# Reordering the seven-product paired FFN tiles: product order, PSUM read-outs, weight splits, sums and activation splits across PE, ACT, DVE and SP

A Trainium2 kernel in raw Bass, reviewed for correctness before it was run.

## The reference

~~~python
import math
import jax, jax.numpy as jnp
from jax import lax
import numpy as np
D_MODEL = 1024
BATCH = 1
SEQ = 512
DEPTH = 1
DEC_BATCH = 8
DEC_SEQ = 4
PAST_LEN = 1024
PAGE_SIZE = 128
D_CONV = D_MODEL // 2
CONV_GROUPS = 8
CONV_W = 3
N_HEADS = 4
HEAD_DK = 64
HEAD_DV = 2 * HEAD_DK
D_ATTN = N_HEADS * HEAD_DV
D_MIX = D_CONV + D_ATTN
D_IN = 3 * D_CONV + 3 * D_ATTN
N_MEM = 256
MEM_HEADS = 4
MEM_DH = D_MODEL // MEM_HEADS
D_FF = 2816
FFN_W = 3
REL_BUCKETS = 32
REL_MAX_EXACT = 16
REL_MAX_DIST = 128
Q_BLOCK = 128
EPS = 1e-6
NEG = -1e30
kernel_name = "hymba_conv_diffattn_decoder_step"
def rmsnorm(x, w):
    xf = x.astype(jnp.float32)
    y = xf * lax.rsqrt(jnp.mean(xf * xf, axis=-1, keepdims=True) + EPS)
    return (y * w.astype(jnp.float32)).astype(x.dtype)
def causal_dwconv(x, prefix, w, b):
    width = w.shape[0]
    t = x.shape[1]
    xp = jnp.concatenate([prefix.astype(x.dtype), x], axis=1)
    y = b
    for j in range(width):
        y = y + w[j] * xp[:, j:j + t]
    return y, xp[:, -(width - 1):]
def t5_bucket(rel):
    n = jnp.maximum(rel, 0)
    nf = jnp.maximum(n, 1).astype(jnp.float32)
    large = REL_MAX_EXACT + (jnp.log(nf / REL_MAX_EXACT) / math.log(REL_MAX_DIST / REL_MAX_EXACT)
                             * (REL_BUCKETS - REL_MAX_EXACT)).astype(jnp.int32)
    large = jnp.minimum(large, REL_BUCKETS - 1)
    return jnp.where(n < REL_MAX_EXACT, n, large)
def diff_attn_core(q, k, v, q_pos, k_pos, rel_bias, lam):
    rel = q_pos[:, None] - k_pos[None, :]
    bias = rel_bias[t5_bucket(rel)].astype(jnp.float32)
    bias = jnp.where((rel >= 0)[..., None], bias, NEG)
    bias = jnp.transpose(bias, (2, 0, 1))[None, :, None]
    s = jnp.einsum('bqhcd,bkhcd->bhcqk', q, k).astype(jnp.float32) * (HEAD_DK ** -0.5) + bias
    p = jax.nn.softmax(s, axis=-1)
    a = p[:, :, 0] - lam * p[:, :, 1]
    return jnp.einsum('bhqk,bkhd->bqhd', a.astype(v.dtype), v)
def diff_attn_prompt(q, k, v, rel_bias, lam):
    b, s = q.shape[0], q.shape[1]
    nb = s // Q_BLOCK
    qb = jnp.transpose(q.reshape(b, nb, Q_BLOCK, N_HEADS, 2, HEAD_DK), (1, 0, 2, 3, 4, 5))
    k_pos = jnp.arange(s)
    def block(args):
        i, q_i = args
        q_pos = i * Q_BLOCK + jnp.arange(Q_BLOCK)
        return diff_attn_core(q_i, k, v, q_pos, k_pos, rel_bias, lam)
    out = lax.map(block, (jnp.arange(nb), qb))
    return jnp.transpose(out, (1, 0, 2, 3, 4)).reshape(b, s, N_HEADS, HEAD_DV)
def split_mix(z):
    o = [0, D_CONV, 2 * D_CONV, 3 * D_CONV, 3 * D_CONV + D_ATTN, 3 * D_CONV + 2 * D_ATTN, D_IN]
    return [z[..., o[i]:o[i + 1]] for i in range(6)]
def head_norm(o, w, lam_init):
    o = rmsnorm(o, w) * (1.0 - lam_init)
    return o.reshape(o.shape[0], o.shape[1], D_ATTN)
def memory_kv(mem, norm_mem_w, w_ckv):
    kv = rmsnorm(mem, norm_mem_w) @ w_ckv
    b, m = mem.shape[0], mem.shape[1]
    return (kv[..., :D_MODEL].reshape(b, m, MEM_HEADS, MEM_DH),
            kv[..., D_MODEL:].reshape(b, m, MEM_HEADS, MEM_DH))
def cross_attn(h, mk, mv, w_cq, w_co):
    b, t = h.shape[0], h.shape[1]
    q = (h @ w_cq).reshape(b, t, MEM_HEADS, MEM_DH)
    s = jnp.einsum('bqhd,bkhd->bhqk', q, mk).astype(jnp.float32) * (MEM_DH ** -0.5)
    p = jax.nn.softmax(s, axis=-1)
    o = jnp.einsum('bhqk,bkhd->bqhd', p.astype(mv.dtype), mv).reshape(b, t, D_MODEL)
    return o @ w_co
def conv_ffn(h, prefix, w_up, conv_w, conv_b, w_down):
    up = h @ w_up
    c, new_state = causal_dwconv(up, prefix, conv_w, conv_b)
    g, u = c[..., :D_FF], c[..., D_FF:]
    return (jax.nn.silu(g) * u) @ w_down, new_state
def setup_inputs(seed: int = 0) -> dict:
    key = jax.random.key(seed)
    ks = jax.random.split(key, 40)
    n_pages = PAST_LEN // PAGE_SIZE
    n_used = DEC_BATCH * n_pages
    n_phys = n_used + n_used // 4
    f32 = jnp.float32
    def nrm(k, shape, scale=1.0):
        return jax.random.normal(k, shape, f32) * scale
    page_table = jax.random.permutation(ks[0], n_phys)[:n_used].reshape(DEC_BATCH, n_pages).astype(jnp.int32)
    return {
        "x_prompt": nrm(ks[1], (BATCH, SEQ, D_MODEL)),
        "x_sample": nrm(ks[2], (DEC_BATCH, DEC_SEQ, D_MODEL)),
        "mem_prompt": nrm(ks[3], (BATCH, N_MEM, D_MODEL)),
        "cache_k": nrm(ks[4], (DEPTH, n_phys, PAGE_SIZE, N_HEADS, 2 * HEAD_DK)),
        "cache_v": nrm(ks[5], (DEPTH, n_phys, PAGE_SIZE, N_HEADS, HEAD_DV)),
        "page_table": page_table,
        "state_conv_mix": nrm(ks[6], (DEPTH, DEC_BATCH, CONV_W - 1, D_CONV)),
        "state_conv_ffn": nrm(ks[7], (DEPTH, DEC_BATCH, FFN_W - 1, 2 * D_FF)),
        "cache_mem_k": nrm(ks[8], (DEPTH, DEC_BATCH, N_MEM, MEM_HEADS, MEM_DH)),
        "cache_mem_v": nrm(ks[9], (DEPTH, DEC_BATCH, N_MEM, MEM_HEADS, MEM_DH)),
        "rel_bias": nrm(ks[10], (REL_BUCKETS, N_HEADS), 0.5),
        "norm_mix_w": 1.0 + nrm(ks[11], (DEPTH, D_MODEL), 0.02),
        "w_in": nrm(ks[12], (DEPTH, D_MODEL, D_IN), D_MODEL ** -0.5),
        "conv_mix_w": nrm(ks[13], (DEPTH, CONV_W, D_CONV), CONV_W ** -0.5),
        "conv_mix_b": nrm(ks[14], (DEPTH, D_CONV), 0.02),
        "lambda_q1": nrm(ks[15], (DEPTH, HEAD_DK), 0.1),
        "lambda_k1": nrm(ks[16], (DEPTH, HEAD_DK), 0.1),
        "lambda_q2": nrm(ks[17], (DEPTH, HEAD_DK), 0.1),
        "lambda_k2": nrm(ks[18], (DEPTH, HEAD_DK), 0.1),
        "subln_w": 1.0 + nrm(ks[19], (DEPTH, HEAD_DV), 0.02),
        "w_out": nrm(ks[20], (DEPTH, D_MIX, D_MODEL), D_MIX ** -0.5),
        "norm_cross_w": 1.0 + nrm(ks[21], (DEPTH, D_MODEL), 0.02),
        "norm_mem_w": 1.0 + nrm(ks[22], (DEPTH, D_MODEL), 0.02),
        "w_cq": nrm(ks[23], (DEPTH, D_MODEL, D_MODEL), D_MODEL ** -0.5),
        "w_ckv": nrm(ks[24], (DEPTH, D_MODEL, 2 * D_MODEL), D_MODEL ** -0.5),
        "w_co": nrm(ks[25], (DEPTH, D_MODEL, D_MODEL), D_MODEL ** -0.5),
        "norm_ffn_w": 1.0 + nrm(ks[26], (DEPTH, D_MODEL), 0.02),
        "w_up": nrm(ks[27], (DEPTH, D_MODEL, 2 * D_FF), D_MODEL ** -0.5),
        "conv_ffn_w": nrm(ks[28], (DEPTH, FFN_W, 2 * D_FF), FFN_W ** -0.5),
        "conv_ffn_b": nrm(ks[29], (DEPTH, 2 * D_FF), 0.02),
        "w_down": nrm(ks[30], (DEPTH, D_FF, D_MODEL), D_FF ** -0.5),
        "norm_final_w": 1.0 + nrm(ks[31], (D_MODEL,), 0.02),
    }
def reference(x_prompt, x_sample, mem_prompt, cache_k, cache_v, page_table, state_conv_mix,
              state_conv_ffn, cache_mem_k, cache_mem_v, rel_bias, norm_mix_w, w_in, conv_mix_w,
              conv_mix_b, lambda_q1, lambda_k1, lambda_q2, lambda_k2, subln_w, w_out,
              norm_cross_w, norm_mem_w, w_cq, w_ckv, w_co, norm_ffn_w, w_up, conv_ffn_w,
              conv_ffn_b, w_down, norm_final_w):
    n_pages = PAST_LEN // PAGE_SIZE
    bp, sp = x_prompt.shape[0], x_prompt.shape[1]
    bs, ts = x_sample.shape[0], x_sample.shape[1]
    xp, xs = x_prompt, x_sample
    kp_l, vp_l, ks_l, vs_l = [], [], [], []
    cmp_l, cms_l, cfp_l, cfs_l, mkp_l, mvp_l = [], [], [], [], [], []
    for l in range(DEPTH):
        lam_init = 0.8 - 0.6 * math.exp(-0.3 * l)
        lam = (jnp.exp(jnp.sum(lambda_q1[l].astype(jnp.float32) * lambda_k1[l].astype(jnp.float32)))
               - jnp.exp(jnp.sum(lambda_q2[l].astype(jnp.float32) * lambda_k2[l].astype(jnp.float32)))
               + lam_init)
        gbp, gcp, up_, qp, kp, vp = split_mix(rmsnorm(xp, norm_mix_w[l]) @ w_in[l])
        gbs, gcs, us, qs, kn, vn = split_mix(rmsnorm(xs, norm_mix_w[l]) @ w_in[l])
        pre_p = gcp * up_
        cp, conv_mix_p = causal_dwconv(pre_p, jnp.zeros((bp, CONV_W - 1, D_CONV), pre_p.dtype),
                                       conv_mix_w[l], conv_mix_b[l])
        yconv_p = gbp * cp
        cs, conv_mix_s = causal_dwconv(gcs * us, state_conv_mix[l], conv_mix_w[l], conv_mix_b[l])
        yconv_s = gbs * cs
        qp5 = qp.reshape(bp, sp, N_HEADS, 2, HEAD_DK)
        kp4 = kp.reshape(bp, sp, N_HEADS, 2 * HEAD_DK)
        vp4 = vp.reshape(bp, sp, N_HEADS, HEAD_DV)
        op = diff_attn_prompt(qp5, kp4.reshape(bp, sp, N_HEADS, 2, HEAD_DK), vp4, rel_bias, lam)
        yattn_p = head_norm(op, subln_w[l], lam_init)
        qs5 = qs.reshape(bs, ts, N_HEADS, 2, HEAD_DK)
        kn4 = kn.reshape(bs, ts, N_HEADS, 2 * HEAD_DK)
        vn4 = vn.reshape(bs, ts, N_HEADS, HEAD_DV)
        k_past = cache_k[l][page_table].reshape(bs, n_pages * PAGE_SIZE, N_HEADS, 2 * HEAD_DK)
        v_past = cache_v[l][page_table].reshape(bs, n_pages * PAGE_SIZE, N_HEADS, HEAD_DV)
        k_all = jnp.concatenate([k_past.astype(kn4.dtype), kn4], axis=1)
        v_all = jnp.concatenate([v_past.astype(vn4.dtype), vn4], axis=1)
        q_pos = PAST_LEN + jnp.arange(ts)
        k_pos = jnp.arange(PAST_LEN + ts)
        os_ = diff_attn_core(qs5, k_all.reshape(bs, PAST_LEN + ts, N_HEADS, 2, HEAD_DK), v_all,
                             q_pos, k_pos, rel_bias, lam)
        yattn_s = head_norm(os_, subln_w[l], lam_init)
        xp = xp + jnp.concatenate([yconv_p, yattn_p], axis=-1) @ w_out[l]
        xs = xs + jnp.concatenate([yconv_s, yattn_s], axis=-1) @ w_out[l]
        mkp, mvp = memory_kv(mem_prompt, norm_mem_w[l], w_ckv[l])
        xp = xp + cross_attn(rmsnorm(xp, norm_cross_w[l]), mkp, mvp, w_cq[l], w_co[l])
        xs = xs + cross_attn(rmsnorm(xs, norm_cross_w[l]), cache_mem_k[l].astype(xs.dtype),
                             cache_mem_v[l].astype(xs.dtype), w_cq[l], w_co[l])
        fp, conv_ffn_p = conv_ffn(rmsnorm(xp, norm_ffn_w[l]),
                                  jnp.zeros((bp, FFN_W - 1, 2 * D_FF), xp.dtype),
                                  w_up[l], conv_ffn_w[l], conv_ffn_b[l], w_down[l])
        fs, conv_ffn_s = conv_ffn(rmsnorm(xs, norm_ffn_w[l]), state_conv_ffn[l],
                                  w_up[l], conv_ffn_w[l], conv_ffn_b[l], w_down[l])
        xp = xp + fp
        xs = xs + fs
        kp_l.append(kp4); vp_l.append(vp4); ks_l.append(kn4); vs_l.append(vn4)
        cmp_l.append(conv_mix_p); cms_l.append(conv_mix_s)
        cfp_l.append(conv_ffn_p); cfs_l.append(conv_ffn_s)
        mkp_l.append(mkp); mvp_l.append(mvp)
    y_prompt = rmsnorm(xp, norm_final_w)
    y_sample = rmsnorm(xs, norm_final_w)
    return (y_prompt, y_sample, jnp.stack(kp_l), jnp.stack(vp_l), jnp.stack(ks_l), jnp.stack(vs_l),
            jnp.stack(cmp_l), jnp.stack(cms_l), jnp.stack(cfp_l), jnp.stack(cfs_l),
            jnp.stack(mkp_l), jnp.stack(mvp_l))
_drawn_inputs = setup_inputs
def setup_inputs(seed=0):
    import zlib
    import numpy as np
    out = dict(_drawn_inputs(seed))
    spreads = {}
    factors = {'conv_mix_b': 5.322,
     'lambda_k1': 2.876,
     'lambda_k2': 4.525,
     'subln_w': 6.432,
     'norm_cross_w': 8.0,
     'norm_mem_w': 2.821,
     'norm_ffn_w': 2.793,
     'conv_ffn_b': 4.885,
     'norm_final_w': 2.901}
    for name, (base, spread) in spreads.items():
        noise = np.random.default_rng([zlib.crc32(name.encode()), seed]).standard_normal(out[name].shape)
        drawn = base * np.exp(spread * noise) if base else spread * noise
        out[name] = __import__('jax').numpy.asarray(drawn.astype(out[name].dtype))
    for name, factor in factors.items():
        out[name] = (out[name] * factor).astype(out[name].dtype)
    return out
~~~

## The kernel before

This version passed the check below.

Parts that the change does not touch are left out, as marked.

~~~python
from contextlib import ExitStack
import numpy as np
import concourse.bass as bass
from concourse import mybir
F32 = mybir.dt.float32
F32R = mybir.dt.float32r
I32 = mybir.dt.int32
ALU = mybir.AluOpType
ACT = mybir.ActivationFunctionType
AX = mybir.AxisListType
P = 128
D_MODEL, SEQ, DEC_BATCH, DEC_SEQ, PAST, PAGE = 1024, 512, 8, 4, 1024, 128
D_CONV, HEADS, DK, DV, N_MEM, D_FF, BUCKETS = 512, 4, 64, 128, 256, 2816, 32
MEM_DH = D_MODEL // HEADS
EPS, NEG = 1e-6, -1e30
LAM_INIT = 0.2
KT = D_MODEL // P
CT = D_CONV // P
FT = D_FF // P
HALF_P, HALF_S = SEQ // 2, DEC_BATCH * DEC_SEQ // 2
HALF = HALF_P + HALF_S
TOK = 2 * HALF
BLOCK = [0, P, HALF + HALF_S, HALF + HALF_S + P]
NPAGES = PAST // PAGE
GROUPS, GB = 2, 4
SELF_UNITS = SEQ // P * HEADS
FFN_GROUPS = [range(0, 4), range(4, 8), range(8, 12), range(12, 16), range(16, 22)]
PAIRED = list(range(5, 20, 2))
DIST = 384
W_RING, W_HI_RING = 4, 3
C_PAGE_RING = 8
VEC_ROWS = 5 * KT + 3 * CT + CT + 1
V_MIX, V_CROSS, V_MEM, V_FFN, V_FINAL = 0, KT, 2 * KT, 3 * KT, 4 * KT
V_CW, V_CB, V_SUB = 5 * KT, 5 * KT + 3 * CT, 5 * KT + 4 * CT
# ... lines 35 to 52 left out
    return m
OUT_AND_KEYS = [("out", n) for n in range(5)]
OUT_AND_KEYS += [("mem", 0), ("out", 5), ("mem", 1), ("out", 6), ("mem", 2), ("out", 7)]
OUT_AND_KEYS += [("mem", n) for n in range(3, KT)]
LAST_DOWN = f"down{len(FFN_GROUPS) - 1}"
def make_ffn_order():
    order = []
    for g, group in enumerate(FFN_GROUPS):
        for j, i in enumerate(group):
            beside = [(f"down{g - 1}", "add", n) for n in (2 * j, 2 * j + 1)] if g and j < 4 else []
            if i in PAIRED:
                q = PAIRED.index(i)
                order += [("prod", q, r) for r in (1, 2, 5, 6)] + beside[:1]
                order += [("prod", q, r) for r in (3, 7)] + beside[1:] + [("prod", q, 4)]
            else:
                order += [("up", "gate", i), ("up", "up", i)] + beside
    return order + [(LAST_DOWN, "add", n) for n in range(KT)]
FFN_ORDER = make_ffn_order()
def make_tiles():
    tiles = []
    def add(phase, kind, i, weight, row0, rows, col):
        tiles.append(dict(phase=phase, kind=kind, i=i, weight=weight, row0=row0, kt=rows // P,
                          col=col, first=all(w["phase"] != phase for w in tiles), n=len(tiles)))
    for h in range(HEADS):
        add("in", "q", h, "w_in", 0, D_MODEL, 3 * D_CONV + h * P)
    for h in range(HEADS):
# ... lines 79 to 90 left out
    for n in range(KT):
        add("co", "add", n, "w_co", 0, D_MODEL, n * P)
    for phase, kind, i in FFN_ORDER:
        if phase == "prod":
            continue
        if phase == "up":
            add("up", kind, i, "w_up", 0, D_MODEL, i * P + (D_FF if kind == "up" else 0))
        else:
            group = FFN_GROUPS[int(phase[4:])]
            add(phase, "add", i, "w_down", group[0] * P, len(group) * P, i * P)
    return tiles
TILES = make_tiles()
TILE = {(t["phase"], t["kind"], t["i"]): t["n"] for t in TILES}
FIRST_BY_HALF, AFTER_IN = TILE["in", "gb", 0], TILE["out", "add", 0]
BY_HALF = range(FIRST_BY_HALF, AFTER_IN)
VALUES = range(TILE["mem", "value", 0], TILE["mem", "value", KT - 1] + 1)
FFN_FIRST = TILE[FFN_ORDER[0]]
PRODUCTS = [(q, r) for phase, q, r in FFN_ORDER if phase == "prod"]
BY_ACT, BY_DVE = (1, 5, 6, 4), (2, 3, 7)
def make_schedule():
    s = []
    def tile(phase, kind, i):
        s.append(("tile", TILE[phase, kind, i]))
    first, second, third = (TILE["in", "q", h] for h in range(3))
    s += [("apply", "in", 0)] + [("first_split", n, 0, 2) for n in (first, second, third)]
    s += [("part", n, 0) for n in (first, second, third)]
    for k in range(1, KT):
        s.append(("apply", "in", k))
        if k <= 3:
            s.append(("first_split", k - 1, 2, KT))
        s += [("part", n, k) for n in (first, second, third)[:3 if k < 4 else 2]]
# ... lines 122 to 235 left out
    for j in range(12):
# ... lines 237 to 248 left out
        else:
# ... lines 250 to 254 left out
            if j in scale:
                s.append(("cs_scale", scale[j]))
            s += fill + late[j]
            if j in (4, 8):
                s.append(("mv_split", j // 5))
# ... lines 260 to 262 left out
    for n in range(KT):
        tile("co", "add", n)
        if n:
            s += [("apply", "up", n - 1), ("squares", n - 1, "x")]
    s += [("apply", "up", KT - 1), ("squares", KT - 1, "x"), ("sum_split", "up")]
    def split_next(n):
        return [("w_hi", n + 2)] if n + 2 < len(TILES) else [], [("w_lo", n + 2)] if n + 2 < len(TILES) else []
    s.append(("pair_load", 0))
    at = 0
    for j, (phase, kind, n) in enumerate(FFN_ORDER):
        if phase == LAST_DOWN:
            break
        if phase == "prod":
            q, r, i = kind, n, PAIRED[kind]
            s.append(("prod", q, r))
            if r == 2:
                s.append(("pair_out", q, 1))
            if r == 5:
                s += [("pair_out", q, 2), ("pair_split", q, 1)]
            if r == 6:
                s.append(("pair_out", q, 5))
            if r == 7:
                s.append(("pair_out", q, 3))
            if r == 4:
                s += [("pair_out", q, 4), ("pair_load", q + 1), ("up_in", i, 1), ("taps", i, 1), ("gate", i), ("act", i)]
            continue
        f = TILE[phase, kind, n]
        hi, lo = split_next(f)
        s.append(("tile", f))
        if phase != "up":
            q = FFN_ORDER[j - 1][1] if FFN_ORDER[j - 1][0] == "prod" else None
            if q is None:
                s += hi + lo + [("add", f)]
                if FFN_ORDER[j - 1][0] == "up" and FFN_ORDER[j - 1][2] + 1 in PAIRED:
                    s.append(("pair_split", PAIRED.index(FFN_ORDER[j - 1][2] + 1), 2))
            elif FFN_ORDER[j - 1][2] == 6:
                s += hi + [("pair_out", q, 6)] + lo + [("add", f)]
            else:
                s += hi + [("pair_out", q, 7), ("up_in", PAIRED[q], 0)] + lo + [("taps", PAIRED[q], 0), ("add", f)]
            continue
        i, second = n, kind == "up"
        soon = PAIRED.index(i + 1) if i + 1 in PAIRED else None
        if not second and i == 0:
            s.append(("norm", "up"))
        s += hi + [("up_in", i, int(second))] + lo
        if not second and 0 < i <= 4:
            s.append(("blend_lo", i - 1))
        s.append(("taps", i, int(second)))
        if not second and soon is not None:
            s += [("sums", soon), ("pair_split", soon, 0)]
        if second:
            s.append(("gate", i))
            if i < 4:
                s.append(("blend", i))
            s.append(("act", i))
    s += [("half_tile", TILE[LAST_DOWN, "add", n]) for n in range(2)]
    for n in range(KT - 1):
        f = TILE[LAST_DOWN, "add", n]
        hi, lo = split_next(f)
        s += [("tile", f)] + hi + lo + [("add", f)]
        if 0 < n < KT - 1:
            s += [("squares", n - 1, "x"), ("apply", "final", n - 1)]
    s += [("last_half", 0, 0), ("squares", n, "x"), ("apply", "final", n), ("last_half", 0, 1)]
    s += [("last_half", 1, 0), ("final", 0), ("last_half", 1, 1), ("scale", 0), ("final", 1), ("scale", 1)]
    return s
SCHEDULE = make_schedule()
HALVED = {step[1] for step in SCHEDULE if step[0] == "half_tile"}
PARTS = {n: sum(step[:2] == ("part", n) for step in SCHEDULE) for n in range(len(TILES))}
FILLS = {
# ... lines 332 to 338 left out
LAST_CUT = (0, HALF, TOK)
Y_PARTS = [(0, 4), (4, 7), (7, KT)]
# ... lines 341 to 397 left out
NUMBERED = number_fills()
PAGE_GROUPS = [(step[1], "k" if step[0] == "k_score" else "v", step[2]) for step in SCHEDULE
               if (step[0] == "k_score" and step[3] == 0) or step[0] == "s_pv"]
PAGE_AREA = [0, 1, 2, 0, 1, 2, 0, 1] + [0, 1] * 4
PAGE_TURN = [PAGE_AREA[:j].count(area) for j, area in enumerate(PAGE_AREA)]
PAGE_LATER = [next((k for k in range(j + 1, len(PAGE_AREA)) if PAGE_AREA[k] == area), None)
# ... lines 404 to 411 left out
def build(nc, t):
    ctx = ExitStack()
    with ctx:
        sems = {}
        def sem(name):
            if name not in sems:
                sems[name] = ctx.enter_context(nc.semaphore(name))
            return sems[name]
        def sb(name, shape, dtype=F32, stack=ctx, side=None):
            return stack.enter_context(nc.sbuf_tensor(name, shape, dtype, side=side))
# ... lines 422 to 527 left out
        CONV = SEQ + 6 * DEC_BATCH
# ... lines 529 to 548 left out
        proj = [ctx.enter_context(nc.psum_tensor(f"proj{i}", [P, 2, 512], F32)) for i in range(2)]
        score = ctx.enter_context(nc.psum_tensor("score", [P, 2, 512], F32))
        bank = {"S0": score[:, 0, :], "S1": score[:, 1, :], "Y0": proj[1][:, 0, :], "SB": proj[1][:, 1, :]}
        THIRD = TILE["in", "q", 2]
# ... lines 553 to 555 left out
        for name in ("T0", "T1"):
            bank[name] = ctx.enter_context(nc.psum_tensor(name, [P, 512], F32))[:, :]
# ... lines 558 to 592 left out
        def wait_product(eng, q, r):
            eng.wait_ge(part_done, len(BY_HALF) + PRODUCTS.index((q, r)) + 1)
        def wait_pair_out(eng, q, r):
            if r in BY_ACT:
                eng.wait_ge(sem("pair_copied"), len(BY_ACT) * q + BY_ACT.index(r) + 1)
            else:
                eng.wait_ge(part_out, 2 * len(BY_HALF) + len(BY_DVE) * q + BY_DVE.index(r) + 1)
        def wait_pair_lo(eng, q, part):
            eng.wait_ge(sem("pair_lo"), 3 * q + (0, 2, 1).index(part) + 1)
        def wait_up_in(eng, i, j):
            eng.wait_ge(sem("up_in"), 2 * i + 1 + j)
            if i in PAIRED:
                eng.wait_ge(sem("pair_scaled"), 2 * PAIRED.index(i) + j + 1)
            else:
                wait_tile_out(eng, TILE["up", ("gate", "up")[j], i])
        def wait_acts_free(eng, i):
            if i < KT:
# ... lines 610 to 623 left out
        def samples_of(banks):
            return free_dims(banks, HALF_P, [(512 - HALF_P, 2), (DEC_SEQ, GB), (1, DEC_SEQ)])
        def sums_of(u, heads=None):
            area = small[:, 56:64] if u // HEADS % 2 == 0 else small[:, 64:72]
            h = u % HEADS
# ... lines 629 to 631 left out
        def by_half(ap):
            return ap.rearrange("p (a b) -> p a b", a=2)
        def seqs(ap, lo, hi):
            return ap[:, :, lo:hi].rearrange("p (a b) q -> p a b q", a=2)
        def block_cols(ap, k, i):
# ... lines 637 to 645 left out
        IN_LAST, OUT_LAST = TILE["in", "gb", CT - 1], TILE["out", "add", KT - 1]
        MEM_FIRST, CQ_LAST, CO_FIRST = TILE["mem", "mem", 0], TILE["cq", "cq", KT - 1], TILE["co", "add", 0]
        norms = [s[1] for s in SCHEDULE if s[0] == "norm"] + ["final"]
        norm_w = {"in": V_MIX, "mem": V_MEM, "cq": V_CROSS, "up": V_FFN, "final": V_FINAL}
        LATE_NORMS = ["mem"]
# ... lines 651 to 653 left out
        LAST = len(TILES) - 1
        block = ctx.enter_context(nc.Block())
        @block.sync
        def _(sp):
# ... lines 658 to 732 left out
            for step, uses, latest in NUMBERED:
# ... lines 734 to 752 left out
                if step == ("tile", TILE["in", "q", HEADS - 1]):
                    load_self(*PAGE_GROUPS[2])
                    read_table(0, 3)
                if (kind == "k_score" and step[3] == HEADS - 1) or kind == "s_pv":
                    later = PAGE_LATER[PAGE_GROUPS.index((step[1], "k" if kind == "k_score" else "v", step[2]))]
                    if later is not None:
                        load_self(*PAGE_GROUPS[later])
                        if 4 <= later < 8:
                            read_table(1, later - 4)
                if step == ("s_new", 1):
                    sp.wait_ge(sem("v_pages_read"), 16)
                    sp.dma_start(mem_t, t["mem_prompt"]).then_inc(sem("mem_loaded"), 16)
                if (kind == "ck_score" and step[3] == 0) or kind == "cs_pv":
                    if cross_loads:
                        load_cross(*cross_loads.pop(0))
                if kind == "pair_load" and arg < len(PAIRED):
                    for j, kind_col in enumerate((D_FF, 0)):
                        if arg:
                            wait_product(sp, arg - 1, (2, 7)[j])
                        sp.dma_start(p_raw[:, j, :, :], t["w_up"][(kind_col + PAIRED[arg] * P) // P, :, :, :]
                                     ).then_inc(sem(f"slot_landed1_{j}"), 16)
                if kind == "scale":
                    cols = slice(LAST_CUT[arg], LAST_CUT[arg + 1])
                    for n, (k0, k1) in enumerate(Y_PARTS):
                        sp.wait_ge(sem("y_ready"), 1 + n + len(Y_PARTS) * arg)
                        sp.dma_start(t["out_y"][:, k0:k1, cols], x[:, k0:k1, cols]).then_inc(sem("y_saved"), 16)
        @block.gpsimd
        def _(pool):
            pool.memset(rel[BUCKETS:BUCKETS + 1, :], NEG).then_inc(sem("set_up"), 1)
            pool.wait_ge(sem("set_up"), 1)
            pool.memset(norm_area[:, 0:P], 1.0).then_inc(sem("set_up"), 1)
# ... lines 784 to 809 left out
            for step, uses, latest in NUMBERED:
# ... lines 811 to 877 left out
                if kind == "taps":
# ... lines 879 to 891 left out
                    if (i, j) == (FT - 1, 1):
                        pool.wait_ge(sem("f_state_ready"), 2 * FT)
                        pool.dma_start(t["out_conv_ffn"], f_state[:, :, :]).then_inc(sem("f_saved"), 16)
            for name, n in (("k_saved", 16 * HEADS), ("v_saved", 32), ("mix_saved", 16), ("mk_saved", 16),
# ... lines 896 to 898 left out
        def _(pe):
# ... lines 900 to 913 left out
            def tile(n, latest, k0, k1):
# ... lines 915 to 932 left out
                for k in range(k0, k1):
                    if w["first"]:
# ... lines 935 to 945 left out
                        elif w["phase"].startswith("down"):
                            pe.wait_ge(sem("act_ready"), FFN_GROUPS[int(w["phase"][4:])][k] + 1)
                    at = FFN_GROUPS[int(w["phase"][4:])][k] % KT if w["phase"].startswith("down") else k
                    w_h, w_l = w_hi[:, n % W_HI_RING, k, :], w_lo[:, n % W_RING, k, :]
# ... lines 950 to 971 left out
            def last_half(half, part):
# ... lines 973 to 979 left out
                for k in range(4) if part == 0 else range(4, kt):
# ... lines 981 to 983 left out
                    pe.matmul(out, w_h, lo[:, at, cols], start=False, stop=False)
                    mm = pe.matmul(out, w_l, hi[:, at, cols], start=False, stop=(k == kt - 1))
                if part:
                    mm.then_inc(tile_done if half else sem("last_half_done"), 1)
            def product(q, r, latest):
                one, two = slice(0, HALF), slice(HALF, TOK)
                name = pair_bank(q, r)
                if q == 0 and r in (1, 2, 5) or q == 1 and r == 1:
                    wait_taken(pe, name, latest[name])
                if r == 1:
                    wait_pair_lo(pe, q, 0)
                    if q >= 2:
                        wait_pair_out(pe, q - 2, 4)
                if r == 2 and q:
                    wait_pair_out(pe, q - 1, 2)
                if r == 5:
                    wait_pair_lo(pe, q, 2)
                    if q:
                        wait_pair_out(pe, q - 1, 3)
                    else:
                        pe.wait_ge(sem("blend_lo"), 4)
                if r == 6:
                    wait_pair_out(pe, q, 1)
                if r == 3:
                    wait_pair_lo(pe, q, 1)
                    wait_pair_out(pe, q, 5)
                if r == 7:
                    wait_pair_out(pe, q, 6)
                if r == 4:
                    wait_pair_out(pe, q, 7)
                out = bank[name][:, 0:HALF]
                for k in range(4):
                    if r in (1, 2, 4):
                        at, cols = (k, one) if r == 1 else (k + 4, one if r == 2 else two)
                        act_h, act_l = d_hi[:, at, cols], d_lo[:, at, cols]
                    else:
                        mixed_at = {5: 0, 6: 1, 7: 2, 3: 3}[r]
                        act_h, act_l = e_hi[:, k, mixed_at, :], e_lo[:, k, mixed_at, :]
                    if r in (5, 6, 4):
                        m = {5: 0, 6: 1, 4: 2}[r]
                        w_h, w_l = t_hi[:, m, k, :], t_lo[:, m, k, :]
                    else:
                        m, at = {1: (0, k), 2: (0, k + 4), 7: (1, k), 3: (1, k + 4)}[r]
                        w_h, w_l = p_hi[:, m, at, :], p_lo[:, m, at, :]
                    joins = r in (6, 3, 7, 4)
                    pe.matmul(out, w_h, act_h, start=(k == 0 and not joins), stop=False, skip_group_check=joins)
                    pe.matmul(out, w_h, act_l, start=False, stop=False, skip_group_check=joins)
                    mm = pe.matmul(out, w_l, act_h, start=False, stop=(k == 3), skip_group_check=joins)
# ... lines 1032 to 1039 left out
            for step, uses, latest in NUMBERED:
                kind, arg = step[0], step[1] if len(step) > 1 else None
                if kind == "norm":
# ... lines 1043 to 1045 left out
                    for half, use in enumerate(uses):
# ... lines 1047 to 1049 left out
                        if arg == "in":
                            pe.matmul(out, ones[:, :].bitcast(F32), sums[:, cols], start=True, stop=True).then_inc(full[use[0]], 1)
                            continue
                        pe.wait_ge(sem("sums_split"), m)
# ... lines 1054 to 1059 left out
                    pe.wait_ge(sem("set_up"), 1)
                    wait_empty(pe, uses[0])
                    pe.matmul(bank[uses[0][0]][0:HEADS, 0:DIST], rel[0:BUCKETS + 1, :], onehot[0:BUCKETS + 1, :],
                              start=True, stop=True).then_inc(full[uses[0][0]], 1)
                elif kind == "part":
                    tile(arg, latest, step[2], step[2] + 1)
                elif kind == "unit":
                    unit(*step[1:])
                elif kind == "tile" and arg in VALUES:
                    values(arg)
                elif kind in ("tile", "half_tile") and arg not in BY_HALF:
                    kt = TILES[arg]["kt"]
                    begun = kt - 1 if arg in HALVED else PARTS[arg]
                    if kind == "half_tile" or begun < kt:
                        tile(arg, latest, *((0, begun) if kind == "half_tile" else (begun, kt)))
                elif kind == "v_out":
                    wait_tile_out(pe, TILE["in", "v", arg])
                    turn(uses[0], [(block_cols(gates, arg % 2, i), i * P) for i in range(4)])
                    turn(uses[1], [(block_cols(gates, arg % 2, 4), 0)])
                elif kind == "k_score":
                    g, kq, h = step[1:]
                    out = bank[uses[0][0]]
                    if h == 0:
                        pe.wait_ge(sem("q_rows_ready"), 2 * HEADS)
                        wait_empty(pe, uses[0])
# ... lines 1085 to 1261 left out
                elif kind == "final":
                    wait_empty(pe, uses[0])
                    wait_pair_out(pe, len(PAIRED) - 1, 4)
                    pe.wait_ge(sem("sums_added"), KT * norms.index("final") + KT - 1)
                    cols = slice(LAST_CUT[arg], LAST_CUT[arg + 1])
                    out = bank[uses[0][0]][:, 0:cols.stop - cols.start]
# ... lines 1268 to 1271 left out
        def _(act):
# ... lines 1273 to 1278 left out
            def split_hi(n):
# ... lines 1280 to 1285 left out
                act.activation(w_hi[:, n % W_HI_RING, 0:kt, :], w_raw[:, n % W_RING, 0:kt, :],
                               ACT.Copy).then_inc(w_hi_ready, 1)
            def rstd_of(out, in_, width_scale):
                done(act.activation(out, in_, ACT.Ln, bias=eps[0:out.shape[0], 0:1], scale=width_scale))
# ... lines 1290 to 1292 left out
            act.wait_ge(sem("set_up"), 2)
            act.activation(ones[:, :], norm_area[:, 0:P], ACT.Copy).then_inc(sem("ones_set"), 1)
            for step, uses, latest in NUMBERED:
                kind, arg = step[0], step[1] if len(step) > 1 else None
# ... lines 1297 to 1310 left out
                elif kind == "squares":
                    q = squares[0]
                    squares[0] += 1
                    if q == KT * norms.index("final"):
                        act.preload_act_table_set("natural_log_exp_and_others")
                        wait_product(act, len(PAIRED) - 1, 4)
                    if q >= 2:
                        act.wait_ge(sem("sums_added"), q - 1)
# ... lines 1319 to 1332 left out
                elif kind == "sum_split":
                    m = norms.index(arg)
                    width = N_MEM if arg == "mem" else TOK
                    act.wait_ge(sem("sums_added"), KT * (m + 1))
                    act.activation(split_sums[:, 1, 0:width], sums[:, 0:width], ACT.Copy).then_inc(sem("sums_hi"), 1)
                elif kind == "norm":
                    act.wait_ge(sem("set_up"), 3)
# ... lines 1340 to 1350 left out
                elif kind == "apply":
                    k, w = step[2], vec[:, norm_w[arg] + step[2]:norm_w[arg] + step[2] + 1]
                    if arg == "final":
                        act.activation(x[:, k, :], x[:, k, :], ACT.Copy, scale=w).then_inc(ready["final"], 1)
                    elif arg != "mem":
                        if arg == "cq":
# ... lines 1357 to 1391 left out
                elif kind == "mix":
                    act.wait_ge(sem("mix_done"), arg + 1)
                    act.activation(b_hi[:, arg, :], mixed, ACT.Copy).then_inc(sem("mixed_hi"), 1)
                elif kind == "w_hi":
                    split_hi(arg)
                elif kind == "tile":
# ... lines 1398 to 1413 left out
                    if w["kind"] == "mem":
                        if w["i"] == 0:
                            act.wait_ge(sem("k_saved"), 16 * HEADS)
                            act.wait_ge(sem("v_saved"), 32)
                            act.wait_ge(sem("mix_saved"), 16)
                        act.activation(mk_t[:, w["i"], :], out[:, 0, 0:N_MEM], ACT.Copy).then_inc(tile_out[arg % 2], 1)
                elif kind == "v_out":
                    wait_full(act, uses[1])
# ... lines 1422 to 1427 left out
                elif kind == "s_norm":
                    wait_full(act, uses[0])
                    src, out = bank[uses[0][0]], o_sbs[1]
                    if arg == 0:
                        act.activation(o_sbs[0], src, ACT.Copy).then_inc(free[uses[0][0]], 1)
                        wait_taken(act, *uses[0])
                        src = o_sbs[0]
# ... lines 1435 to 1450 left out
                elif kind in ("s_out", "p_out"):
# ... lines 1452 to 1456 left out
                    else:
                        act.activation(b_hi[:, 4:8, BLOCK[arg]:BLOCK[arg] + P], quads[uses[0][0]],
                                       ACT.Copy, scale=sub_w[:, 0:1]).then_inc(sem("attn_hi"), 1)
                elif kind == "p_score":
                    i, h = step[1:]
# ... lines 1462 to 1495 left out
                elif kind == "c_pv":
                    wait_full(act, uses[0])
                    act.activation(prompt(a_hi[:, arg, :]), by_half(bank[uses[0][0]]), ACT.Copy).then_inc(sem("cross_hi"), 1)
                elif kind == "cs_soft":
                    act.wait_ge(sem("rows_max"), GROUPS + arg + 1)
# ... lines 1501 to 1517 left out
                elif kind == "cs_copy":
                    wait_full(act, uses[0])
                    act.activation(o_cross[:, 0:512], bank["S0"], ACT.Copy).then_inc(free["S0"], 1)
                elif kind == "cs_out":
                    for j in range(2):
# ... lines 1523 to 1528 left out
                elif kind == "taps":
# ... lines 1530 to 1535 left out
                    act.wait_ge(sem("fvec_loaded"), 16)
                    n = j * FT + i
                    act.activation(conv[:, j, 0:CONV], up_pad[:, j, i % 2, 0:CONV], ACT.Identity,
                                   bias=fvec[:, 6 * FT + n:6 * FT + n + 1], scale=fvec[:, n:n + 1]
                                   ).then_inc(sem("first_tap"), 1)
                elif kind == "gate":
                    act.wait_ge(sem("conv_ffn_done"), 2 * arg + 1)
                    act.activation(conv[:, 0, 0:CONV], conv[:, 0, 0:CONV], ACT.Silu).then_inc(sem("silu_done"), 1)
                elif kind == "act":
                    act.wait_ge(sem("gated"), arg + 1)
                    wait_acts_free(act, arg)
                    act.activation(a_hi[:, arg % KT, :], gated, ACT.Copy).then_inc(sem("act_hi"), 1)
                elif kind == "blend":
                    if arg:
                        act.wait_ge(sem("blend_raw"), arg)
                    for j in range(2):
                        k = arg + 4 * j
                        act.activation(xw[:, j, :], x[:, k, :], ACT.Copy, scale=vec[:, V_FFN + k:V_FFN + k + 1]
                                       ).then_inc(sem("xw_ready"), 1)
                elif kind == "blend_lo":
                    act.wait_ge(sem("blend_raw"), arg + 1)
                    act.activation(e_hi[:, arg, :, :], e_raw[:, arg, :, :], ACT.Copy).then_inc(sem("blend_hi"), 1)
                elif kind == "pair_split":
                    q, part = step[1:]
                    if part == 0:
                        act.wait_ge(sem("slot_landed1_0"), 16 * (PAGE_AREA.count(1) + q + 1))
                    else:
                        act.wait_ge(sem("sums_made"), q + 1)
                    if q:
                        wait_product(act, q - 1, (2, 7, 4)[part])
                    src, dst = (t_raw[:, :, :, :], t_hi[:, :, :, :]) if part == 2 else (p_raw[:, part, :, :], p_hi[:, part, :, :])
                    act.activation(dst, src, ACT.Copy).then_inc(sem("pair_hi"), 1)
                elif kind == "pair_out" and step[2] in BY_ACT:
                    q, r = step[1:]
                    wait_product(act, q, r)
                    if q:
                        act.wait_ge(sem("pair_scaled"), 2 * q)
                    j, cols = int(r in (5, 6)), slice(0, HALF) if r in (1, 6) else slice(HALF, TOK)
                    act.activation(y_pair[:, j, cols], bank[pair_bank(q, r)][:, 0:HALF], ACT.Copy).then_inc(sem("pair_copied"), 1)
                elif kind == "last_half" and step[2]:
                    cols = slice(LAST_CUT[arg], LAST_CUT[arg + 1])
                    act.wait_ge(sem("last_out"), arg + 1)
                    if arg == 0:
                        act.wait_ge(sem("sums_added"), KT * norms.index("final") + KT - 2)
                    act.activation(square[:, 1, cols], x[:, KT - 1, cols], ACT.Square).then_inc(sem("last_squared"), 1)
                elif kind == "final":
# ... lines 1582 to 1588 left out
        def _(dve):
# ... lines 1590 to 1618 left out
            for step, uses, latest in NUMBERED:
# ... lines 1620 to 1655 left out
                elif kind == "sum_split":
                    width = N_MEM if arg == "mem" else TOK
                    dve.wait_ge(sem("sums_hi"), norms.index(arg))
                    dve.wait_ge(sem("sums_added"), KT * (norms.index(arg) + 1))
                    dve.tensor_tensor(split_sums[:, 0, 0:width], sums[:, 0:width],
                                      split_sums[:, 1, 0:width].bitcast(F32), ALU.subtract).then_inc(sem("sums_split"), 1)
# ... lines 1662 to 1701 left out
                elif kind == "unit":
# ... lines 1703 to 1719 left out
                    else:
                        dve.tensor_tensor(gates[:, 0, cols], out, rstd2[:, cols], ALU.mult).then_inc(part_out, 1)
                elif kind == "tile" and (arg in BY_HALF or arg >= FFN_FIRST):
                    continue
                elif kind == "w_lo":
                    split_lo(arg)
                elif kind == "add":
# ... lines 1727 to 1729 left out
                elif kind == "up_in":
                    i, j = step[1:]
                    pad = up_pad[:, j, i % 2, :]
                    if i >= 2:
                        dve.wait_ge(sem("conv_ffn_done"), 2 * (i - 2) + 1 + j)
                        dve.wait_ge(sem("f_state_ready"), 2 * (i - 2) + 1 + j)
                    else:
                        dve.wait_ge(sem("f_prefix_loaded"), 16)
                    if (i, j) == (0, 0):
                        dve.wait_ge(sem("rstd_ready"), 7)
                    if i in PAIRED:
                        q = PAIRED.index(i)
                        y = y_pair[:, 1 - j, :]
                        wait_pair_out(dve, q, 7)
                        if j:
                            wait_pair_out(dve, q, 4)
                        mine, few, taken = prompt(y), samples(y), sem("pair_scaled")
                    else:
                        n = TILE["up", ("gate", "up")[j], i]
                        dve.wait_ge(tile_done, n + 1)
                        mine, few, taken = prompt_of(proj[n % 2][:, :, :]), samples_of(proj[n % 2][:, :, :]), tile_out[n % 2]
                    dve.tensor_tensor(by_half(pad[:, 2:2 + SEQ]), mine, prompt(rstd), ALU.mult).then_inc(sem("up_in"), 1)
                    dve.tensor_tensor(free_dims(pad, 4 + SEQ, [(6 * GB, 2), (6, GB), (1, DEC_SEQ)]), few, samples(rstd),
                                      ALU.mult).then_inc(taken, 1)
                elif kind == "taps":
                    i, j = step[1:]
                    n = j * FT + i
                    pad, out = up_pad[:, j, i % 2, :], conv[:, j, 0:CONV]
                    dve.wait_ge(sem("first_tap"), 2 * i + j + 1)
                    dve.wait_ge(sem("fvec_loaded"), 16)
                    done(dve.scalar_tensor_tensor(out=out, in0=pad[:, 1:1 + CONV], scalar=fvec[:, 2 * FT + n:2 * FT + n + 1],
                                                  in1=out, op0=ALU.mult, op1=ALU.add))
                    dve.scalar_tensor_tensor(out=out, in0=pad[:, 2:2 + CONV], scalar=fvec[:, 4 * FT + n:4 * FT + n + 1],
                                             in1=out, op0=ALU.mult, op1=ALU.add).then_inc(sem("conv_ffn_done"), 1)
                elif kind == "gate":
                    dve.wait_ge(sem("silu_done"), arg + 1)
                    dve.wait_ge(sem("conv_ffn_done"), 2 * arg + 2)
# ... lines 1767 to 1787 left out
                elif kind == "sums":
# ... lines 1789 to 1799 left out
                    done(dve.tensor_tensor(t_raw[:, 1, :, :], t_raw[:, 0, :, :], b22, ALU.subtract))
                    dve.tensor_tensor(t_raw[:, 2, :, :], t_raw[:, 1, :, :], b21, ALU.add).then_inc(sem("sums_made"), 1)
                elif kind == "pair_split":
                    q, part = step[1:]
                    dve.wait_ge(sem("pair_hi"), 3 * q + (0, 2, 1).index(part) + 1)
                    dve.wait_ge(sem("sums_made"), q + 1)
                    if part == 2:
                        dst, raw, hi = t_lo[:, :, :, :], t_raw[:, :, :, :], t_hi[:, :, :, :]
                    else:
                        dst, raw, hi = p_lo[:, part, :, :], p_raw[:, part, :, :], p_hi[:, part, :, :]
                    dve.tensor_tensor(dst, raw, hi.bitcast(F32), ALU.subtract).then_inc(sem("pair_lo"), 1)
                elif kind == "pair_out" and step[2] in BY_DVE:
                    q, r = step[1:]
# ... lines 1813 to 1903 left out
                elif kind == "s_scale":
                    dve.wait_ge(sem("rows_exp"), arg + 1)
                    done(dve.reciprocal(small[:, 2:3], small[:, 1:2]))
                    done(dve.tensor_tensor(small[:, 3:4], small[:, 2:3], lam_row[:, :], ALU.mult))
                    dve.tensor_scalar(s_sb, s_sb, small[:, 3:4], None, ALU.mult).then_inc(sem("rows_prob"), 1)
                elif kind == "s_turn":
                    for use, rows, a0, n in ((uses[0], P, 0, 8 * GB), (uses[1], 32, 8 * GB, GB)):
# ... lines 1911 to 1936 left out
                elif kind == "p_score":
# ... lines 1938 to 1953 left out
                    else:
                        settle()
                        dve.tensor_scalar(bias, most, -1.0, None, ALU.mult).then_inc(sem("unit_max"), 1)
                elif kind == "p_scale":
                    dve.wait_ge(sem("p_rstd"), arg + 1)
# ... lines 1959 to 2018 left out
                elif kind == "cs_scale":
                    dve.wait_ge(sem("rows_exp"), GROUPS + arg + 1)
                    done(dve.reciprocal(c_small[:, 18:19], c_small[:, 17:18]))
                    dve.tensor_scalar(c_s, c_s, c_small[:, 18:19], None, ALU.mult).then_inc(sem("rows_prob"), 1)
                elif kind == "cs_copy":
                    wait_full(dve, uses[1])
# ... lines 2025 to 2055 left out
_OUTS = [("y", (P, KT, TOK)), ("k", (P, HEADS, TOK)), ("v_prompt", (1, 1, SEQ, HEADS, DV)),
# ... lines 2057 to 2096 left out
def kernel(**inputs):
# ... lines 2098 to 2105 left out
    for name, a in given.items():
        arrays[f"in_{name}"] = a
        t[name] = nc.dram_tensor(f"in_{name}", a.shape, mybir.dt.from_np(a.dtype), kind="ExternalInput").ap()
    for name, shape in _OUTS:
        t[f"out_{name}"] = nc.dram_tensor(f"out_{name}", shape, F32, kind="ExternalOutput").ap()
    t["scratch_bias"] = nc.dram_tensor("scratch_bias", (HEADS, DIST), F32, kind="Internal").ap()
# ... lines 2112 to 2115 left out
~~~

## The change

For the FFN columns computed as seven half-size products, the change spreads the neighbouring down-projection tiles between products 2 and 5 and between 6 and 7, and runs product 7 before product 3. PE then has other work while ACT and DVE read out the bank that the next product joins. The weight sums for the next pair move to the end of the current pair, the high part of the sums gets its own step `pair_hi`, and one low-part weight split and most activation splits move later. Half tiles before the FFN are again cut in the middle rather than before their last k.

~~~diff
--- before.py
+++ after.py
@@ -61,10 +61,10 @@
         for j, i in enumerate(group):
             beside = [(f"down{g - 1}", "add", n) for n in (2 * j, 2 * j + 1)] if g and j < 4 else []
             if i in PAIRED:
                 q = PAIRED.index(i)
-                order += [("prod", q, r) for r in (1, 2, 5, 6)] + beside[:1]
-                order += [("prod", q, r) for r in (3, 7)] + beside[1:] + [("prod", q, 4)]
+                order += [("prod", q, r) for r in (1, 2)] + beside[:1] + [("prod", q, r) for r in (5, 6)]
+                order += beside[1:] + [("prod", q, r) for r in (7, 3, 4)]
             else:
                 order += [("up", "gate", i), ("up", "up", i)] + beside
     return order + [(LAST_DOWN, "add", n) for n in range(KT)]
 FFN_ORDER = make_ffn_order()
@@ -105,9 +105,10 @@
 BY_HALF = range(FIRST_BY_HALF, AFTER_IN)
 VALUES = range(TILE["mem", "value", 0], TILE["mem", "value", KT - 1] + 1)
 FFN_FIRST = TILE[FFN_ORDER[0]]
 PRODUCTS = [(q, r) for phase, q, r in FFN_ORDER if phase == "prod"]
-BY_ACT, BY_DVE = (1, 5, 6, 4), (2, 3, 7)
+BY_ACT, BY_DVE = (1, 5, 6, 4), (2, 7, 3)
+ACT_LATER = [i for i in range(len(FFN_GROUPS[0]), FT) if i not in PAIRED and i < FFN_GROUPS[-1][4]]
 def make_schedule():
     s = []
     def tile(phase, kind, i):
         s.append(("tile", TILE[phase, kind, i]))
@@ -275,31 +276,34 @@
         if phase == "prod":
             q, r, i = kind, n, PAIRED[kind]
             s.append(("prod", q, r))
             if r == 2:
-                s.append(("pair_out", q, 1))
-            if r == 5:
-                s += [("pair_out", q, 2), ("pair_split", q, 1)]
+                s += [("pair_out", q, 1), ("pair_out", q, 2)]
             if r == 6:
-                s.append(("pair_out", q, 5))
-            if r == 7:
-                s.append(("pair_out", q, 3))
+                s += [("pair_out", q, 5), ("pair_out", q, 6)]
+            if r == 3:
+                s += [("pair_out", q, 7), ("pair_out", q, 3), ("up_in", i, 0)]
             if r == 4:
-                s += [("pair_out", q, 4), ("pair_load", q + 1), ("up_in", i, 1), ("taps", i, 1), ("gate", i), ("act", i)]
+                s += [("taps", i, 0), ("pair_out", q, 4), ("pair_load", q + 1), ("up_in", i, 1), ("taps", i, 1), ("gate", i)]
+                s += [("w_lo", late)] + [("sums", q + 1)] * (i + 2 in PAIRED) + [("act", i)]
             continue
         f = TILE[phase, kind, n]
         hi, lo = split_next(f)
         s.append(("tile", f))
         if phase != "up":
             q = FFN_ORDER[j - 1][1] if FFN_ORDER[j - 1][0] == "prod" else None
-            if q is None:
+            if q is not None and FFN_ORDER[j - 1][2] == 6:
+                late = f + 2
+                s += hi + [("add", f)]
+            else:
                 s += hi + lo + [("add", f)]
-                if FFN_ORDER[j - 1][0] == "up" and FFN_ORDER[j - 1][2] + 1 in PAIRED:
-                    s.append(("pair_split", PAIRED.index(FFN_ORDER[j - 1][2] + 1), 2))
-            elif FFN_ORDER[j - 1][2] == 6:
-                s += hi + [("pair_out", q, 6)] + lo + [("add", f)]
-            else:
-                s += hi + [("pair_out", q, 7), ("up_in", PAIRED[q], 0)] + lo + [("taps", PAIRED[q], 0), ("add", f)]
+                if q is not None:
+                    s.append(("pair_split", q, 1))
+                if FFN_ORDER[j - 1][0] == "up":
+                    i = FFN_ORDER[j - 1][2]
+                    if i + 1 in PAIRED:
+                        s.append(("pair_split", PAIRED.index(i + 1), 2))
+                    s.append(("act", i))
             continue
         i, second = n, kind == "up"
         soon = PAIRED.index(i + 1) if i + 1 in PAIRED else None
         if not second and i == 0:
@@ -308,14 +312,15 @@
         if not second and 0 < i <= 4:
             s.append(("blend_lo", i - 1))
         s.append(("taps", i, int(second)))
         if not second and soon is not None:
-            s += [("sums", soon), ("pair_split", soon, 0)]
+            s += [("sums", soon)] * (soon == 0) + [("pair_split", soon, 0), ("pair_hi", soon)]
         if second:
             s.append(("gate", i))
             if i < 4:
                 s.append(("blend", i))
-            s.append(("act", i))
+            if i < len(FFN_GROUPS[0]) or i not in ACT_LATER:
+                s.append(("act", i))
     s += [("half_tile", TILE[LAST_DOWN, "add", n]) for n in range(2)]
     for n in range(KT - 1):
         f = TILE[LAST_DOWN, "add", n]
         hi, lo = split_next(f)
@@ -767,9 +772,9 @@
                         load_cross(*cross_loads.pop(0))
                 if kind == "pair_load" and arg < len(PAIRED):
                     for j, kind_col in enumerate((D_FF, 0)):
                         if arg:
-                            wait_product(sp, arg - 1, (2, 7)[j])
+                            wait_product(sp, arg - 1, (2, 3)[j])
                         sp.dma_start(p_raw[:, j, :, :], t["w_up"][(kind_col + PAIRED[arg] * P) // P, :, :, :]
                                      ).then_inc(sem(f"slot_landed1_{j}"), 16)
                 if kind == "scale":
                     cols = slice(LAST_CUT[arg], LAST_CUT[arg + 1])
@@ -1003,13 +1008,13 @@
                     else:
                         pe.wait_ge(sem("blend_lo"), 4)
                 if r == 6:
                     wait_pair_out(pe, q, 1)
+                if r == 7:
+                    wait_pair_lo(pe, q, 1)
+                    wait_pair_out(pe, q, 6)
                 if r == 3:
-                    wait_pair_lo(pe, q, 1)
                     wait_pair_out(pe, q, 5)
-                if r == 7:
-                    wait_pair_out(pe, q, 6)
                 if r == 4:
                     wait_pair_out(pe, q, 7)
                 out = bank[name][:, 0:HALF]
                 for k in range(4):
@@ -1068,9 +1073,9 @@
                 elif kind == "tile" and arg in VALUES:
                     values(arg)
                 elif kind in ("tile", "half_tile") and arg not in BY_HALF:
                     kt = TILES[arg]["kt"]
-                    begun = kt - 1 if arg in HALVED else PARTS[arg]
+                    begun = PARTS[arg] if arg not in HALVED else kt // 2 if arg < FFN_FIRST else kt - 1
                     if kind == "half_tile" or begun < kt:
                         tile(arg, latest, *((0, begun) if kind == "half_tile" else (begun, kt)))
                 elif kind == "v_out":
                     wait_tile_out(pe, TILE["in", "v", arg])
@@ -1554,18 +1559,22 @@
                                        ).then_inc(sem("xw_ready"), 1)
                 elif kind == "blend_lo":
                     act.wait_ge(sem("blend_raw"), arg + 1)
                     act.activation(e_hi[:, arg, :, :], e_raw[:, arg, :, :], ACT.Copy).then_inc(sem("blend_hi"), 1)
-                elif kind == "pair_split":
+                elif kind == "pair_split" and step[2] < 2:
                     q, part = step[1:]
                     if part == 0:
                         act.wait_ge(sem("slot_landed1_0"), 16 * (PAGE_AREA.count(1) + q + 1))
                     else:
                         act.wait_ge(sem("sums_made"), q + 1)
                     if q:
-                        wait_product(act, q - 1, (2, 7, 4)[part])
-                    src, dst = (t_raw[:, :, :, :], t_hi[:, :, :, :]) if part == 2 else (p_raw[:, part, :, :], p_hi[:, part, :, :])
-                    act.activation(dst, src, ACT.Copy).then_inc(sem("pair_hi"), 1)
+                        wait_product(act, q - 1, (2, 3)[part])
+                    act.activation(p_hi[:, part, :, :], p_raw[:, part, :, :], ACT.Copy).then_inc(sem("pair_hi"), 1)
+                elif kind == "pair_hi":
+                    act.wait_ge(sem("sums_made"), arg + 1)
+                    if arg:
+                        wait_product(act, arg - 1, 4)
+                    act.activation(t_hi[:, :, :, :], t_raw[:, :, :, :], ACT.Copy).then_inc(sem("pair_hi"), 1)
                 elif kind == "pair_out" and step[2] in BY_ACT:
                     q, r = step[1:]
                     wait_product(act, q, r)
                     if q:
@@ -1739,9 +1748,9 @@
                         dve.wait_ge(sem("rstd_ready"), 7)
                     if i in PAIRED:
                         q = PAIRED.index(i)
                         y = y_pair[:, 1 - j, :]
-                        wait_pair_out(dve, q, 7)
+                        wait_pair_out(dve, q, 3)
                         if j:
                             wait_pair_out(dve, q, 4)
                         mine, few, taken = prompt(y), samples(y), sem("pair_scaled")
                     else:
~~~

## The check

The check is the build for the chip, then a run in the instruction-level simulator with its race detector on. The run must end, and the outputs must be finite and agree with the reference within bounds. The ways it can end:

A. it passes
B. a data race: two accesses to the same memory (SBUF, PSUM or DRAM) that nothing orders, a PSUM bank conflict among them
C. a semaphore race: a wait that different increments can meet, or an increment or clear that is not ordered with a wait and can change what the wait sees
D. deadlock or hang: instructions wait on each other for ever, whether the build finds the cycle, the simulator stops, or the run times out
E. NaN or inf turns up in an output or on the way
F. wrong values: finite, but they differ from the reference by more than the check allows
G. a read of memory that was never written or still holds another tile's data, or an access out of bounds
H. the build refuses the kernel: no space, an operand or instruction that the hardware rules do not allow, or a check of the builder such as low-precision accumulation
I. the chip stops the program with an error

## The review, before the run

Order per pair, derived from `make_ffn_order`: products 1, 2, down tile f, 5, 6, down tile f+1, 7, 3, 4. Each paired column sits at j=1 or j=3 of its group, so `beside` always holds two tiles.

**Counted semaphores.**
- `part_done`: `PRODUCTS` comes from the same `FFN_ORDER` that PE walks, so the indices follow the new order.
- `part_out`: DVE issues `pair_out` 2, 7, 3. `BY_DVE = (2, 7, 3)` matches.
- `pair_copied`: ACT issues 1, 5, 6, 4. This matches `BY_ACT`.
- `pair_hi`: ACT runs `pair_split(q,0)`, `pair_hi(q)`, `pair_split(q,1)`, giving 3q+1, 3q+2, 3q+3. DVE's `(0, 2, 1).index(part)` expects exactly these, and DVE raises `pair_lo` in the same order 0, 2, 1.
- `sums_made`: `sums(0)` comes at gate 4, and `sums(q+1)` at r==4 for q=0..6 (`i + 2 in PAIRED`). Each occurs once, in order.
- Activations: `ACT_LATER` is 4, 6, …, 18. Each of these is followed by a down tile that appends `("act", i)`. Columns 0–3, 20 and 21 keep the immediate step and paired ones run at r==4. All 22 appear once, ascending.

**PSUM banks.** By the waits, 1, 6, 7 and 4 share a bank, 5 and 3 another, and 2 has its own.
- 6 waits for copy 1, 7 for copy 6, 4 for read-out 7, and 3 for copy 5.
- The next pair's 5 waits for read-out 3, and its 2 for read-out 2. Product 1 waits for copy 4 two pairs back.
- Product 4 no longer implies that read-out 3 is finished. The next user of that bank waits for it by name. The end of the kernel is covered because `up_in(i,0)` waits for it on DVE before all later DVE work.

**`y_pair`.** The gate half needs read-outs 5+7 and 6+3. `wait_pair_out(dve, q, 3)` names the last DVE index, so it covers 7 and 2 too. The up half also waits for copy 4. Overwriting waits for `pair_scaled`.

**Weight buffers.**
- `p_hi[1]` and `p_raw[1]` are last read by product 3. Both the ACT split and the SP load changed from 7 to 3.
- PE waits `wait_pair_lo(pe, q, 1)` at 7, now the first user; 3 follows in PE order.
- `t_hi`: `pair_hi` waits for `sums_made` and for product 4 of the previous pair.
- `t_raw`: the earlier `sums(q+1)` runs after DVE's `up_in(i,1)`, which waited for copy 4 and hence product 4. Even if `t_lo` shares that memory, nothing reads it any more.

**Late low split.** `late = f + 2` is set at the tile after product 6, where f is that tile. PE's next tile is f+1, already split at the previous down tile. Tile f+2 needs the late one. DVE's order stays ascending, and `w_lo` precedes `sums(q+1)`, so it does not wait for the new load.

**Deadlock.**
- DVE at `sums(q+1)` needs the load SP issues after product 3. Product 3 needs only copies 5 and 6 and `pair_lo` 1, all earlier.
- ACT's `taps(i,0)` precedes copy 4 and needs `up_in(i,0)`, which does not need copy 4. PE's product 4 needs read-out 7, which DVE does before 3.
- ACT's `pair_hi(0)` waits for `sums(0)`. DVE reaches that with only ACT steps already passed.

**`gated`.** It now lives across one down tile (across `w_lo` and `sums` for paired columns). The next `taps` and `gate` still come after `act(i)`.

**Half tiles.** `(0, begun)` and `(begun, kt)` still cover every k once. The cut at `kt // 2` only moves work later.

**Numerics.** Each bank receives the same sums in the same order.

**Least trust:** the hidden body of DVE's `pair_out` and the waits inside `sums`. An unseen reliance on 3 preceding 7 would be there. PE's product 7 already waits for copy 6, so even a missing wait in those read-outs is covered transitively.

Chances: A 86%, B 4%, C 1%, D 5%, E 0.5%, F 2%, G 0.5%, H 1%, I 0%.

Forecast: A.

## The result

The version passed the check. It also gave the right result on a Trainium2 chip.

## An earlier try

An earlier version of this change failed with a data race:

~~~text
RaceCondition: Single-core race (core 0)
READ(y_pair) without proper synchronization with prior op WRITE(y_pair) which is DVE instruction #621, but this READ is only synchronized with DVE instructions through #620.
Prior Instruction I-11911 : DVE TensorTensor wait:S[pair_copied]>=3 out=[dt.float32@y_pair_set+544:[[1088, 128], [1, 272]]] in=[dt.float32@T1_set:[[512, 128], [1, 272]], dt.float32@y_pair_set+544:[[1088, 128], [1, 272]]] op=AluOpType.add  update:S[part_out]++1
Current Instruction I-11915 : DVE TensorTensor wait:S[part_out]>=22 out=[dt.float32@up_pad_set+564:[[2248, 128], [1, 512]]] in=[dt.float32@y_pair_set+544:[[1088, 128], [288, 2], [1, 256]], dt.float32@rstd_set:[[544, 128], [288, 2], [1, 256]]] op=AluOpType.mult  update:S[up_in]++1
~~~

From that version to this one:

~~~diff
--- before.py
+++ after.py
@@ -1743,19 +1743,19 @@
                         dve.wait_ge(sem("conv_ffn_done"), 2 * (i - 2) + 1 + j)
                         dve.wait_ge(sem("f_state_ready"), 2 * (i - 2) + 1 + j)
                     else:
                         dve.wait_ge(sem("f_prefix_loaded"), 16)
                     if (i, j) == (0, 0):
                         dve.wait_ge(sem("rstd_ready"), 7)
                     if i in PAIRED:
                         q = PAIRED.index(i)
                         y = y_pair[:, 1 - j, :]
-                        wait_pair_out(dve, q, 7)
+                        wait_pair_out(dve, q, 3)
                         if j:
                             wait_pair_out(dve, q, 4)
                         mine, few, taken = prompt(y), samples(y), sem("pair_scaled")
                     else:
                         n = TILE["up", ("gate", "up")[j], i]
                         dve.wait_ge(tile_done, n + 1)
                         mine, few, taken = prompt_of(proj[n % 2][:, :, :]), samples_of(proj[n % 2][:, :, :]), tile_out[n % 2]
                     dve.tensor_tensor(by_half(pad[:, 2:2 + SEQ]), mine, prompt(rstd), ALU.mult).then_inc(sem("up_in"), 1)
                     dve.tensor_tensor(free_dims(pad, 4 + SEQ, [(6 * GB, 2), (6, GB), (1, DEC_SEQ)]), few, samples(rstd),
~~~

## Which parts matter

Each of these was run through the same check:

- the change without its part at lines 771 to 1011 (from `wait_product(sp, arg - 1, (2, 7)[j])`) of the kernel before: failed with a data race ("RaceCondition: Single-core race (core 0) / READ(p_lo) without proper synchronization with prior op WRITE(p_lo) which is DVE instruction #618, but this READ is only synchronized with DVE instructions through #614. / Prior Instruction I-11903 : DVE TensorTensor wait:S[sums_made]>=1 out=[dt.float32r@p_lo_set+1024:[[2048, 128], [1, 1024]]] in=[dt.float32@p_raw_set+1024:[[2048, 128], [1, 1024]], dt.float32@p_hi_set+1024:[[2048, 128], [1, 1024]]] op=AluOpType.subtract  update:S[pair_lo]++1")
- the change without its part at lines 1565 to 1743 (from `wait_product(act, q - 1, (2, 7, 4)[part])`) of the kernel before: read memory that it had not written, or went out of bounds ("RuntimeError: Attempt to read data for sbuf tensor t_hi (id: 22) accessed memory that's potentially conflicting with /   - norm_area (line 426, ")

## Why

The change holds because each wait that depended on product 3 preceding product 7 moved with the new order. Runs fix two of these waits, and a third place of the change.

**The gate half of `y_pair`.** `up_in(i, 0)` reads `y_pair[:, 1, :]`, and read-outs 7 and 3 on DVE add into it. `BY_DVE = (2, 7, 3)` makes read-out 3 the last of a pair's three `part_out` increments, so the wait must be `wait_pair_out(dve, q, 3)`.

The earlier try kept `wait_pair_out(dve, q, 7)` and raced. The writer waits `S[pair_copied]>=3`, which is pair 0's copy 6, so the pair is q = 0. There index 1 of `BY_DVE` gives the printed wait of 22, and read-out 3 is increment 23. The writer adds bank T1 into offset 544 for 272 columns, the first token half of slot 1. The reader covers the prompt columns of that slot.

Both instructions are on DVE. The detector still refused, because queue order alone does not make a read after a write safe. The Trainium skill's page "VectorE: DVE Perf Modes" says the same of the chip. One index value in a wait decided this.

**The low weights of part 1.** Products 7 and 3 both read `p_lo[:, 1, ...]`, and 7 is now the first. PE therefore does `wait_pair_lo(pe, q, 1)` under `if r == 7:`, and product 3 is covered by PE order.

Leaving out lines 771 to 1011 put that wait back under product 3. The run failed on READ(p_lo) against a DVE write at offset 1024, which is part 1. The writer's wait `S[sums_made]>=1` places it in pair 0. The reader is not printed, but in the visible code product 7 is the only reader that would then lack the wait.

**The high part of the sums.** `t_hi` is now written only in the new branch `elif kind == "pair_hi":`, since the old branch carries `and step[2] < 2`.

Counting from the hunk header, that condition is line 1558, so it stayed when lines 1565 to 1743 were left out. The `pair_hi` branch went, so nothing wrote `t_hi`. The tool refused a read of `t_hi` as potentially conflicting with `norm_area`. That cut also restored the old `up_in` wait, so it tests the branch and not that line.

**Held by reading only (each alternative not run).**
- `pair_hi` counts: ACT increments in the order part 0, `pair_hi`, part 1. DVE's `(0, 2, 1).index(part)` expects 3q+1, 3q+2, 3q+3. Putting `pair_hi` after part 1 would give the counts another meaning.
- Banks: 6 waits for copy 1, 7 for copy 6, 4 for read-out 7, and 3 for copy 5. The next pair's product 5 waits for read-out 3 of the pair before. By the visible code, losing the waits of 6, 7 or 4 could let PE write a bank that is still being read. The wait of 3 is also implied by the wait of 7 for the later copy 6, and that of the next pair's 5 by its wait on `pair_lo`, which DVE raises after `up_in(i, 0)` has waited for read-out 3.
- `t_raw`: `sums(q+1)` follows, on DVE, the `pair_split` of part 2 that waited for ACT's copy of pair q.
- Late low split: `late = f + 2` is set at the down tile after product 6. PE next needs f+1, already split at the down tile before it.
- No cycle at the new place of `sums(q+1)`: in schedule order it follows `pair_load(q+1)`. SP issues that load after product 3, which, beyond PE's earlier work, needs copies 5 and 6 and `pair_lo` for part 1, all earlier.

**Not settled.** The SP wait `(2, 3)[j]` was left out only together with the PE waits, so its own need is not shown. By the visible code products read `p_hi` and `p_lo`. Product 7 already follows the low split. The cut `kt // 2` and the later `act` steps were not run separately.

## On a chip

This version also gave the right result on a Trainium2 chip, so the inputs run there showed no fault. A missing wait on a bank can cost more there than a refused run: the Trainium skill's page "PSUM — Partial Sum Buffer" says that a bank collision raises an error and mostly corrupts the data read. The result does not say how many chip runs were made.

## The review in hindsight

The forecast was right. The deciding step was taking each wait that named product 7 or 3 and asking which of the two is now first and which last. "`wait_pair_out(dve, q, 3)` names the last DVE index, so it covers 7 and 2 too" is the line that separates this version from the earlier try. "PE waits `wait_pair_lo(pe, q, 1)` at 7, now the first user" is the line on the wait that raced when it was put back under product 3.

There is one slip of name. The review says "`p_hi[1]` and `p_raw[1]` are last read by product 3". The visible `product` reads `p_hi` and `p_lo`, while `p_raw` is read by the splits on ACT and DVE and, it appears, by the sums. The conclusion that the load is safe stands.

"Least trust" went to the hidden read-out body and the waits inside `sums`. The runs shown failed instead at the `up_in` wait, the `p_lo` wait and the `pair_hi` branch, all of which the review had traced by line.

## What to carry to other kernels

When work items are reordered, list every wait that names one by index. A wait that guards a first use must move to the new first user, and a wait that stands for "all done" must name the new last item in the counting tuple. Check this also where writer and reader share an engine: the race detector refused a same-engine read after a write whose semaphore wait was one short, and the Trainium skill's page "VectorE: DVE Perf Modes" reports stale reads measured between consecutive instructions without a semaphore. When a branch is narrowed and its work moves to a new step kind, confirm that some engine handles that kind and still writes the buffer.
